# A change to a kernel

A Trainium2 kernel in raw Bass. Each change is traced through the code before it is run; then its result is given, and at the end why.

## The inputs

From the reference program:

~~~python
D_MODEL = 2048
BATCH = 1
SEQ = 256
DEPTH = 2
CHUNK = 64
D_MIX = D_MODEL
N_MIXERS = 4
GROUP_W = D_MIX // N_MIXERS
LRU_HEADS = 4
LRU_BLOCK = GROUP_W // LRU_HEADS
LRU_CONV = 4
LRU_C = 8.0
SCONV_W = 3
GLA_HEADS = 4
GLA_DK = GROUP_W // (2 * GLA_HEADS)
GLA_DV = GROUP_W // GLA_HEADS
GLA_RANK = 16
GLA_TAU = 16.0
ATT_HEADS = 4
ATT_HD = GROUP_W // ATT_HEADS
ATT_PREV_CHUNKS = 8
ATT_BAND = ATT_PREV_CHUNKS + 1
REL_CLIP = 256
N_GROUPS = 4
EXPERTS_PER_GROUP = 4
N_EXPERTS = N_GROUPS * EXPERTS_PER_GROUP
TOP_K = 2
D_EXPERT = D_MODEL // 4
LN_EPS = 1e-5
RMS_EPS = 1e-6
DN_ALPHA = (2 * DEPTH) ** 0.25
DN_BETA = (8 * DEPTH) ** -0.25
IN_SPLITS = (GROUP_W, GROUP_W,
             GROUP_W, GROUP_W, GROUP_W,
             GLA_HEADS * GLA_DK, GLA_HEADS * GLA_DK, GROUP_W, GROUP_W, GLA_RANK,
             GROUP_W, GROUP_W, GROUP_W)
D_IN = sum(IN_SPLITS)
SPLIT_POINTS = tuple(int(p) for p in np.cumsum(IN_SPLITS)[:-1])
~~~

The reference program's inputs, by name, type and shape:

~~~text
x: float32 [1, 256, 2048]
ln0_g: float32 [2048]
ln0_b: float32 [2048]
w_in: float32 [2, 2048, 5648]
conv_a_w: float32 [2, 4, 512]
conv_a_b: float32 [2, 512]
lru_wa: float32 [2, 4, 128, 128]
lru_ba: float32 [2, 512]
lru_wx: float32 [2, 4, 128, 128]
lru_bx: float32 [2, 512]
lru_lam: float32 [2, 512]
conv_b_w: float32 [2, 3, 512]
gla_wa2: float32 [2, 16, 256]
gla_ba2: float32 [2, 256]
gla_norm_w: float32 [2, 512]
att_rel_bias: float32 [2, 4, 513]
w_out: float32 [2, 2048, 2048]
ln1_g: float32 [2, 2048]
ln1_b: float32 [2, 2048]
w_rg: float32 [2, 2048, 4]
b_rg: float32 [2, 4]
w_re: float32 [2, 2048, 16]
b_re: float32 [2, 16]
w_gate: float32 [2, 16, 2048, 512]
w_up: float32 [2, 16, 2048, 512]
w_down: float32 [2, 16, 512, 2048]
ln2_g: float32 [2, 2048]
ln2_b: float32 [2, 2048]
~~~

## The kernel

This version passes the check below. Parts that the changes do not touch are left out, as marked.

~~~python
from contextlib import ExitStack
import numpy as np
import concourse.bass as bass
from concourse import mybir
F32 = mybir.dt.float32
I32 = mybir.dt.int32
U32 = mybir.dt.uint32
ALU = mybir.AluOpType
ACT = mybir.ActivationFunctionType
AX = mybir.AxisListType
P = 128
BLK = 64
KB = 256
SLOTS = 3
HALVES = 2 * SLOTS
BIG = 3.0e38
NEG = -1.0e30
W_IN = [("dq", 4112), ("dk", 4624), ("dv", 5136), ("cqk", 2560), ("cv", 3072), ("cg", 3584),
        ("ax", 0), ("ag", 512), ("bc", 1536), ("bh", 2048), ("bb", 1024)]
C_A = 4096
RANK = 16
ROWS = {"conv_a_w": (0, 16), "conv_a_b": (16, 4), "lru_ba": (20, 4), "lru_bx": (24, 4), "lru_lam": (28, 4),
        "conv_b_w": (32, 12), "gla_ba2": (44, 2), "gla_norm_w": (46, 4)}
NROWS = 50
class Signal:
    def __init__(self, sem, per_layer):
        self.sem, self.per_layer = sem, per_layer
    def at(self, layer, k):
        return layer * self.per_layer + k
def trunk(nc, x, ln0_g, ln0_b, w_in, conv_a_w, conv_a_b, lru_wa, lru_ba, lru_wx, lru_bx, lru_lam, conv_b_w,
          gla_wa2, gla_ba2, gla_norm_w, att_rel_bias, w_out, ln1_g, ln1_b, w_rg, b_rg, w_re, b_re,
          w_gate, w_up, w_down, ln2_g, ln2_b, out):
    _, T, D = x.shape
    L, E = w_gate.shape[0], w_gate.shape[1]
    F = w_gate.shape[3]
    KD = D // P
    KF = F // P
    NT = T // P
    CH = 64
    NC = T // CH
    HEADS = 4
    G = w_rg.shape[2]
    NR = G + E
    S = 2 * T
    SP_ = S + BLK
    N_IN = len(W_IN)
    N_OUT = D // 512
    FIRST_E = N_IN + N_OUT
    PER_SLOT = (FIRST_E + 3 * E) // SLOTS
    assert (FIRST_E + 3 * E) % SLOTS == 0 and FIRST_E % SLOTS == 0 and T == 256 and D == 2048 and F == 512
    ALPHA = float((2 * L) ** 0.25)
    LN_EPS, RMS_EPS = 1e-5, 1e-6
    LRU_C, TAU = 8.0, 16.0
    ctx = ExitStack()
    with ctx:
        def sb(name, shape, dt=F32):
            return ctx.enter_context(nc.sbuf_tensor(name, shape, dt))
        def semaphore(name):
            return ctx.enter_context(nc.semaphore(name))
        def signal(name, per_layer):
            return Signal(semaphore(name), per_layer)
        ring = sb("ring", [P, SLOTS, KD * 512])
        h = sb("h", [P, NT, D])
        arena = sb("arena", [P, 88 * KB])
        def area(kib, words):
            return arena[:, kib * KB:kib * KB + words]
        def unit(kib):
            return area(kib, 1024)
        def blocks(ap, n):
            return ap.rearrange("p (b t) -> p b t", b=n)
        hT = area(0, KD * T).rearrange("p (k t) -> p k t", k=KD)
        mixT = area(16, KD * T).rearrange("p (k t) -> p k t", k=KD)
        a_qT, a_kT, a_v, a_H = unit(32), unit(36), unit(40), unit(44)
        a_P = blocks(area(48, HEADS * 384), HEADS)
        a_PT = blocks(area(54, HEADS * 384), HEADS)
        c_qk, c_v, c_g = unit(60), unit(64), unit(68)
        c_bcum, c_t1 = area(72, 512), area(74, 512)
        c_qd, c_ki, c_ke = area(76, 512), area(78, 512), area(80, 512)
        c_aT = area(82, T)[0:RANK, :]
        c_wa2 = area(83, 256)[0:RANK, :]
        c_wca = area(84, KD * RANK).rearrange("p (k r) -> p k r", k=KD)
        c_keT = area(86, 512).rearrange("p (t c) -> p t c", t=NT)
        c_scT = blocks(unit(32), 8)
        c_state = area(36, 3 * 256).rearrange("p (n b v) -> p n b v", n=3, b=2)
        c_sq, c_rs = unit(44), unit(48)
        r_x, r_g, r_u, r_r, r_i = unit(52), unit(56), unit(60), unit(40), unit(76)
        r_w = area(80, 1024).rearrange("p (m h j) -> p m h j", m=2, h=HEADS)
        r_t = unit(32)
        b_c, b_h, b_cv, b_p = unit(64), unit(68), unit(72), unit(36)
        gb1 = area(72, 2 * D).rearrange("p (m n) -> p m n", m=2)
        xgT = area(0, KD * SP_).rearrange("p (k s) -> p k s", k=KD)
        yT = area(36, KD * SP_).rearrange("p (k s) -> p k s", k=KD)
        ySort = area(0, 4 * D).rearrange("p (b n) -> p b n", b=4)
        hot = area(36, 2 * S).rearrange("p (t s) -> p t s", t=NT)
        hotw = area(40, 2 * S).rearrange("p (t s) -> p t s", t=NT)
        xe = area(72, KD * BLK).rearrange("p (k s) -> p k s", k=KD)
        hmid = area(76, KF * BLK).rearrange("p (f s) -> p f s", f=KF)
        sgate = area(77, KF * BLK).rearrange("p (f s) -> p f s", f=KF)
        pw = area(78, 4 * T).rearrange("p (b t) -> p b t", b=4)
        gb2 = area(56, 2 * D).rearrange("p (m n) -> p m n", m=2)
        par_rows = area(32, P)
        ident, ones, before, anti = sb("ident", [P, P]), sb("ones", [P, P]), sb("before", [P, P]), sb("anti", [P, P])
        causal = sb("causal", [P, P])
        lo_row, hi_row = sb("lo_row", [1, P]), sb("hi_row", [1, P])
        par = sb("par", [P, L, NROWS])
        cs, csn = sb("cs", [P, L, 4]), sb("csn", [P, L, 4])
        cur, cur_cs = sb("cur", [P, NROWS]), sb("cur_cs", [P, 2, 4])
        cur_ln = sb("cur_ln", [P, 2, 2, KD])
        sp = sb("sp", [P, 4, L * 4])
        lnc = sb("lnc", [P, 1 + 2 * L, 2, KD])
        wr = area(52, KD * NR).rearrange("p (k n) -> p k n", k=KD)
        br = area(54, NR)
        desc = sb("desc", [P, 4])
        slot_iota = sb("slot_iota", [P, S], mybir.dt.int16)
# ... lines 115 to 119 left out
        def small(at, shape):
            n = int(np.prod(shape))
            ap = arena[:, 48 * KB + at:48 * KB + at + n]
            if len(shape) == 2:
                return ap.rearrange("p (a b) -> p a b", b=shape[1])
            return ap.rearrange("p (a b c) -> p a b c", b=shape[1], c=shape[2])
# ... lines 126 to 131 left out
        M = small(192, (3, NT, 16))
# ... lines 133 to 137 left out
        ps = ctx.enter_context(nc.psum_tensor("ps", [P, 8, 512], F32))
        def banks(b, n):
            return ps[:, b:b + n, :].rearrange("p b n -> p (b n)")
        def slab(slot):
            return ring[:, slot, :].rearrange("p (k n) -> p k n", k=KD)
        def slab_down(slot):
            return ring[:, slot, :].rearrange("p (k n) -> p k n", k=KF)
        slab_loaded = [[semaphore(f"slab_loaded_{s}{i}") for i in range(2)] for s in range(SLOTS)]
        half_used = semaphore("half_used")
        x_loaded, par_loaded, lnc_loaded = semaphore("x_loaded"), semaphore("par_loaded"), semaphore("lnc_loaded")
# ... lines 148 to 150 left out
        gb0_loaded = semaphore("gb0_loaded")
        gb1_loaded, gb2_loaded = signal("gb1_loaded", 32), signal("gb2_loaded", 32)
        stored = semaphore("stored")
        consts = semaphore("consts")
        par_T, par_ready = semaphore("par_T"), semaphore("par_ready")
        sp_in, sp_exp, cs_ready = semaphore("sp_in"), semaphore("sp_exp"), semaphore("cs_ready")
        var_ready, std_ready, xn_ready = (semaphore(n) for n in ("var_ready", "std_ready", "xn_ready"))
        xnT_done, hT_act, hT_dve = (semaphore(n) for n in ("xnT_done", "hT_act", "hT_dve"))
        h_ready = semaphore("h_ready")
# ... lines 160 to 165 left out
            signal(n, 1) for n in ("ca_done", "ca_evac", "la_done", "la_abs", "la_ln", "bc_ready"))
        exps_ready, qk_ready, bl_ready, dec_ready = (signal(n, 1) for n in ("exps_ready", "qk_ready", "bl_ready", "dec_ready"))
        ke_T, ke_evac, gsc_done, gsc_evac = (signal(n, 1) for n in ("ke_T", "ke_evac", "gsc_done", "gsc_evac"))
        kv_done, state_ready, go_done, sq_ready, ms_done, ms_sqrt, gla_done = (
            signal(n, 1) for n in ("kv_done", "state_ready", "go_done", "sq_ready", "ms_done", "ms_sqrt", "gla_done"))
        u_ready, gates_done, sig_ready, at_ready, om_ready, mult_ready, lru_done, gates_free = (
            signal(n, 1) for n in ("u_ready", "gates_done", "sig_ready", "at_ready", "om_ready", "mult_ready",
                                   "lru_done", "gates_free"))
        mixb_ready = signal("mixb_ready", 2)
        logits_done, ex_in, ex_ready, m_ready, ranks_done, tab_ready, hot_ready = (
            signal(n, 1) for n in ("logits_done", "ex_in", "ex_ready", "m_ready", "ranks_done", "tab_ready", "hot_ready"))
        pwT_done, pw_ready = (signal(n, 1) for n in ("pwT_done", "pw_ready"))
        cur_ready = semaphore("cur_ready")
        gath_done = signal("gath_done", KD)
        gath_act, gath_dve = signal("gath_act", KD // 2), signal("gath_dve", KD // 2)
        xe_ready, gu_done, sg_ready, hm_ready, y_done, y_evac = (
            semaphore(n) for n in ("xe_ready", "gu_done", "sg_ready", "hm_ready", "y_done", "y_evac"))
        yS_done = signal("yS_done", 16)
        yS_act, yS_dve = signal("yS_act", 8), signal("yS_dve", 8)
        sc_done, ffn_add = signal("sc_done", 2 * N_OUT), signal("ffn_add", 2 * N_OUT)
        block = ctx.enter_context(nc.Block())
        def expert_row(eng, row, e):
            hi = {0: S, 1: T // BLK, 2: 4096}[row]
            return eng.value_load(tabi[0:1, row, bass.ds(e, 1)], min_val=1 if row == 1 else 0, max_val=hi)
        def bank_order(head):
            return (head % 2) * 2 + head // 2
        def block_start(first, j):
            return nc.s_assert_within(first + j * BLK, 0, S, skip_runtime_bounds_check_because=
                                      "a block starts at or before its expert's last slot")
        @block.sync
        def _(sp_eng):
            eng = sp_eng
            def load(l, slab_index, slot, halves):
                eng.wait_ge(half_used, l * (2 * (FIRST_E + 3 * E)) + (2 * slab_index + 2))
                for i, (dst, src) in enumerate(halves):
                    eng.dma_start(dst, src()).then_inc(slab_loaded[slot][i], 16)
            eng.dma_start(h[:], x[0].rearrange("(t p) n -> p t n", p=P)).then_inc(x_loaded, 16)
            with eng.Fori(0, L) as l:
                for s, (_, c0) in enumerate(W_IN):
                    src = w_in[bass.ds(l, 1), :, c0:c0 + 512].rearrange("o (p k) n -> p (o k) n", k=KD)
                    eng.wait_ge(half_used, l * (2 * (FIRST_E + 3 * E)) + (2 * s + 2))
                    for i in (1, 0):
                        eng.dma_start(slab(s % SLOTS)[:, 8 * i:8 * i + 8, :], src[:, 8 * i:8 * i + 8, :]
                                      ).then_inc(slab_loaded[s % SLOTS][i], 16)
                for c in range(N_OUT):
                    s = N_IN + c
                    src = w_out[bass.ds(l, 1), :, c * 512:c * 512 + 512].rearrange("o (k p) n -> p (o k) n", p=P)
                    load(l, s, s % SLOTS, [(slab(s % SLOTS)[:, 8 * i:8 * i + 8, :], lambda i=i: src[:, 8 * i:8 * i + 8, :])
                                           for i in range(2)])
                with eng.Fori(0, E) as e:
                    for m, w in enumerate((w_gate, w_up)):
                        src = w.rearrange("l e d f -> (l e) d f")[bass.ds(l * E + e, 1)].rearrange(
                            "o (p k) n -> p (o k) n", k=KD)
                        load(l, FIRST_E + 3 * e + m, m, [(slab(m)[:, 8 * i:8 * i + 8, :], lambda i=i: src[:, 8 * i:8 * i + 8, :])
                                                         for i in range(2)])
                    src = w_down.rearrange("l e f d -> (l e) f d")[bass.ds(l * E + e, 1)].rearrange(
                        "o (k p) n -> p (o k) n", p=P)
                    load(l, FIRST_E + 3 * e + 2, 2, [(slab_down(2)[:, 2 * i:2 * i + 2, :], lambda i=i: src[:, 2 * i:2 * i + 2, :])
                                                     for i in range(2)])
            eng.wait_ge(h_ready, NT * (1 + 2 * L))
            eng.dma_start(out[0].rearrange("(t p) n -> p t n", p=P), h[:]).then_inc(stored, 16)
            eng.wait_ge(stored, 16)
        @block.gpsimd
        def _(eng):
            for t in (ident, before, anti, lo_row, hi_row):
                eng.memset(t[:], 0.0)
            eng.memset(causal[:], 1.0)
            eng.memset(ones[:], 1.0)
            eng.memset(carry[:], 0.0)
            eng.drain()
            eng.memset(lo_row[:, 0:CH], NEG)
            eng.memset(hi_row[:, CH:P], 1.0)
            eng.affine_select(out=ident[:], in_=ident[:], compare_op=ALU.not_equal, fill=1.0, base=0,
                              pattern=[[-1, P]], channel_multiplier=1)
            eng.affine_select(out=anti[:], in_=anti[:], compare_op=ALU.not_equal, fill=1.0, base=-(P - 1),
# ... lines 241 to 245 left out
            eng.iota(slot_iota[:], pattern=[[1, S]], base=0, channel_multiplier=0,
                     allow_small_or_imprecise_dtypes=True)
            eng.iota(desc[:], pattern=[[-1, 4]], base=4, channel_multiplier=0,
                     allow_small_or_imprecise_dtypes=True)
            eng.drain()
            eng.affine_select(out=causal[:, CH:P], in_=causal[:, CH:P], compare_op=ALU.is_ge, fill=0.0, base=-CH,
                              pattern=[[0, CH]], channel_multiplier=1).then_inc(consts, 1)
            def affine_h(gb_loaded, gb_value, gb, read_done, read_value, before_last=()):
                eng.wait_ge(gb_loaded, gb_value)
                eng.wait_ge(read_done, read_value)
                for t in range(NT):
                    eng.tensor_tensor(h[:, t, :], h[:, t, :], gb[:, 0, :], ALU.mult)
                eng.drain()
                for sem, value in before_last:
                    eng.wait_ge(sem, value)
                for t in range(NT):
                    eng.tensor_tensor(h[:, t, :], h[:, t, :], gb[:, 1, :], ALU.add).then_inc(h_ready, 1)
            affine_h(gb0_loaded, 32, gb2, xnT_done, 8)
            with eng.Fori(0, L) as l:
# ... lines 265 to 268 left out
                with eng.Fori(0, E) as e:
                    first, n, g0 = expert_row(eng, 0, e), expert_row(eng, 1, e), expert_row(eng, 2, e)
                    with eng.Fori(0, n) as j:
                        eng.wait_ge(gu_done, g0 + j + 1)
                        eng.tensor_copy(xe, xgT[:, :, bass.ds(block_start(first, j), BLK)]).then_inc(xe_ready, 1)
                affine_h(gb2_loaded.sem, gb2_loaded.at(l, 32), gb2, xnT_done, (2 * l + 3) * 8)
        def norm_T_dyn(eng, l, second):
            eng.wait_ge(var_ready, 2 * l + 2 + second)
            eng.activation(rstd[:, :, 0], rstd[:, :, 1], ACT.Sqrt).then_inc(std_ready, 1)
            for c in range(0, 8, 2):
                eng.wait_ge(xnT_done, (2 * l + 1 + second) * 8 + c + 1)
                for k in (2 * c, 2 * c + 1):
                    last = eng.activation(hT[:, k, :], ps[:, c, (k % 2) * T:(k % 2) * T + T], ACT.Identity,
                                          bias=cur_ln[:, second, 1, k:k + 1],
                                          scale=cur_ln[:, second, 0, k:k + 1])
                last.then_inc(hT_act, 1)
        @block.scalar
        def _(eng):
# ... lines 287 to 302 left out
            for m, v in enumerate((ln0_g, ln0_b)):
                eng.dma_start(gb2[:, m, :], v.rearrange("(o n) -> o n", o=1).to_broadcast([P, D])).then_inc(gb0_loaded, 16)
            eng.drain().then_inc(y_evac, 1)
            eng.wait_ge(sp_in, 1)
            eng.activation(sp[:, 1, :], sp[:, 1, :], ACT.Exp).then_inc(sp_exp, 1)
            def norm_T(n, which, base):
                eng.wait_ge(var_ready, base + 1)
                eng.activation(rstd[:, :, 0], rstd[:, :, 1], ACT.Sqrt).then_inc(std_ready, 1)
                for c in range(0, 8, 2):
                    eng.wait_ge(xnT_done, base * 8 + c + 1)
                    for k in (2 * c, 2 * c + 1):
                        last = eng.activation(hT[:, k, :], ps[:, c, (k % 2) * T:(k % 2) * T + T], ACT.Identity,
                                              bias=lnc[:, which, 1, k:k + 1], scale=lnc[:, which, 0, k:k + 1])
                    last.then_inc(hT_act, 1)
            eng.wait_ge(lnc_loaded, 16 * 2 * (1 + 2 * L))
            norm_T(0, 0, 0)
            with eng.Fori(0, L) as l:
                eng.wait_ge(h_ready, (2 * l + 1) * NT)
                for m in range(1):
                    rb = att_rel_bias[bass.ds(l, 1)]
                    src = bass.AP(tensor=rb.tensor, offset=rb.offset + P + 1,
                                  ap=[[1, P], [att_rel_bias.shape[2], HEADS], [1, T]])
                    eng.dma_start(blocks(a_H, HEADS), src).then_inc(small_loaded.sem, 16)
                eng.dma_start(c_wa2, gla_wa2[bass.ds(l, 1)].rearrange("o r c -> (o r) c")).then_inc(small_loaded.sem, 16)
                eng.dma_start(c_wca, w_in[bass.ds(l, 1), :, C_A:C_A + RANK].rearrange("o (p k) n -> p (o k) n", k=KD)
                              ).then_inc(small_loaded.sem, 16)
                dest = {"dq": a_qT, "dk": a_kT, "dv": a_v, "cqk": c_qk, "cv": c_v, "cg": c_g, "ax": r_x, "ag": r_g,
                        "bc": b_c, "bh": b_h}
                def evacuate(s, func=ACT.Copy, scale=1.0):
                    d = dest[W_IN[s][0]]
                    for i in range(2):
                        eng.wait_ge(acc_full.sem, acc_full.at(l, 2 * s + i + 1))
                        eng.activation(d[:, i * 512:i * 512 + 512], ps[:, i, :], func, scale=scale
                                       ).then_inc(z_evac.sem, 1)
# ... lines 337 to 348 left out
                eng.wait_ge(att_pT.sem, att_pT.at(l, 1))
                eng.activation(a_PT, ps[:, 2:6, 0:384], ACT.Copy).then_inc(att_pTs.sem, 1)
                eng.wait_ge(ca_done.sem, ca_done.at(l, 1))
                eng.activation(c_aT, ps[0:RANK, 6, 0:T], ACT.Copy).then_inc(ca_evac.sem, 1)
                evacuate(5, ACT.Silu)
                eng.wait_ge(att_o.sem, att_o.at(l, 1))
# ... lines 355 to 367 left out
                eng.wait_ge(ke_T.sem, ke_T.at(l, 1))
                eng.activation(c_keT.rearrange("p t c -> p (t c)"), ps[:, 3, :], ACT.Copy).then_inc(ke_evac.sem, 1)
                evacuate(7, ACT.Gelu_apprx_tanh)
                eng.wait_ge(go_done.sem, go_done.at(l, 1))
                eng.activation(c_sq, banks(4, 2), ACT.Square).then_inc(sq_ready.sem, 1)
                for m, w in enumerate((lru_wa, lru_wx)):
                    eng.dma_start(r_w[:, m, :, :], w[bass.ds(l, 1)].rearrange("o h i j -> i (o h) j")
                                  ).then_inc(lru_loaded.sem, 16)
                eng.wait_ge(ms_done.sem, ms_done.at(l, 1))
                eng.activation(c_rs, banks(2, 2), ACT.Identity, bias=RMS_EPS, scale=1.0 / P)
                eng.drain()
                eng.activation(c_rs, c_rs, ACT.Sqrt).then_inc(ms_sqrt.sem, 1)
# ... lines 380 to 382 left out
                eng.wait_ge(gates_done.sem, gates_done.at(l, 1))
                for m, (dst, name) in enumerate(((r_r, "lru_ba"), (r_i, "lru_bx"))):
                    for b in range(4):
                        col = ROWS[name][0] + b
                        last = eng.activation(dst[:, b * T:b * T + T], banks(2 + 4 * m, 2)[:, b * T:b * T + T],
                                              ACT.Sigmoid, bias=cur[:, col:col + 1])
                last.then_inc(gates_free.sem, 1)
# ... lines 390 to 402 left out
                eng.wait_ge(lru_done.sem, lru_done.at(l, 1))
                for m, v in enumerate((ln1_g, ln1_b)):
                    eng.dma_start(gb1[:, m, :], v[bass.ds(l, 1)].to_broadcast([P, D])).then_inc(gb1_loaded.sem, 16)
                eng.dma_start(wr[:, :, 0:G], w_rg[bass.ds(l, 1)].rearrange("o (p k) g -> p (o k) g", k=KD)
                              ).then_inc(router_loaded.sem, 16)
                eng.dma_start(wr[:, :, G:NR], w_re[bass.ds(l, 1)].rearrange("o (p k) g -> p (o k) g", k=KD)
                              ).then_inc(router_loaded.sem, 16)
                eng.dma_start(br[:, 0:G], b_rg[bass.ds(l, 1)].to_broadcast([P, G])).then_inc(router_loaded.sem, 16)
                eng.dma_start(br[:, G:NR], b_re[bass.ds(l, 1)].to_broadcast([P, E])).then_inc(router_loaded.sem, 16)
                norm_T_dyn(eng, l, 0)
                eng.wait_ge(ex_in.sem, ex_in.at(l, 1))
                eng.activation(ex, ex, ACT.Exp).then_inc(ex_ready.sem, 1)
                for k in range(0, KD, 2):
                    eng.wait_ge(gath_done.sem, gath_done.at(l, k + 1))
                    eng.activation(xgT[:, k, 0:S], ps[:, k % 8, :], ACT.Identity,
                                   bias=cur_ln[:, 0, 1, k:k + 1], scale=cur_ln[:, 0, 0, k:k + 1]
                                   ).then_inc(gath_act.sem, 1)
                eng.wait_ge(pwT_done.sem, pwT_done.at(l, 1))
                eng.wait_ge(h_ready, (2 * l + 2) * NT)
                eng.activation(pw.rearrange("p b t -> p (b t)"), banks(6, 2), ACT.Copy).then_inc(pw_ready.sem, 1)
                with eng.Fori(0, E) as e:
                    first, n, g0 = expert_row(eng, 0, e), expert_row(eng, 1, e), expert_row(eng, 2, e)
                    with eng.Fori(0, n) as j:
                        eng.wait_ge(gu_done, g0 + j + 2)
                        eng.activation(sgate.rearrange("p f s -> p (f s)"), ps[:, 0, 0:KF * BLK], ACT.Silu
                                       ).then_inc(sg_ready, 1)
                        eng.wait_ge(y_done, g0 + j + 1)
                        eng.activation(yT[:, :, bass.ds(block_start(first, j), BLK)],
                                       banks(2, 2).rearrange("p (k s) -> p k s", k=KD), ACT.Copy).then_inc(y_evac, 1)
                for c in range(0, 16, 2):
                    eng.wait_ge(yS_done.sem, yS_done.at(l, c + 1))
                    eng.activation(ySort[:, c // 4, (c % 4) * 512:(c % 4) * 512 + 512], ps[:, c % 8, :], ACT.Copy
                                   ).then_inc(yS_act.sem, 1)
                eng.wait_ge(yS_done.sem, yS_done.at(l, 16))
                for m, v in enumerate((ln2_g, ln2_b)):
                    eng.dma_start(gb2[:, m, :], v[bass.ds(l, 1)].to_broadcast([P, D])).then_inc(gb2_loaded.sem, 16)
                norm_T_dyn(eng, l, 1)
        @block.tensor
        def _(eng):
            def turn(n):
                eng.wait_ge(xn_ready, (n + 1) * NT)
                for c in range(8):
                    for k in (2 * c, 2 * c + 1):
                        for t in range(NT):
                            o = (k % 2) * T + t * P
                            last = eng.transpose(ps[:, c, o:o + P], h[:, t, k:D:KD], ident[:])
                    last.then_inc(xnT_done, 1)
            eng.wait_ge(consts, 1)
            eng.wait_ge(par_loaded, 16 * 8 * L)
            eng.transpose(ps[:, 0, 0:L * NROWS], par_rows[0:L * NROWS, :], ident[0:L * NROWS, 0:L * NROWS]
                          ).then_inc(par_T, 1)
            eng.wait_ge(par_ready, 1)
            turn(0)
            eng.drain().then_inc(half_used, HALVES)
            eng.drain().then_inc(gu_done, 1)
            def project(l, s, token_major):
                slot = s % SLOTS
                w = slab(slot)
                n_load = l * PER_SLOT + s // SLOTS + 1
                eng.wait_ge(slab_loaded[slot][0], 16 * n_load)
                eng.wait_ge(slab_loaded[slot][1], 16 * n_load)
                for i in range(2):
                    if s >= 1:
# ... lines 466 to 477 left out
            def release():
                eng.drain().then_inc(half_used, 2)
            with eng.Fori(0, L) as l:
                eng.wait_ge(hT_act, (2 * l + 1) * 4)
# ... lines 482 to 488 left out
                for hd in range(HEADS):
                    for t in range(NT):
                        for sbk in range(t + 1):
                            o = ps[:, 2 + hd, (t + sbk) * P:(t + sbk) * P + P]
                            eng.matmul(o, qT[:, hd, t * P:t * P + P], kT[:, hd, sbk * P:sbk * P + P], start=True, stop=False)
                            last = eng.matmul(o, band[:, hd, (t - sbk) * P:(t - sbk) * P + P], anti[:],
                                              start=False, stop=(sbk < t))
                            if sbk == t:
                                last = eng.matmul(o, lo_row[:], hi_row[:], start=False, stop=True)
# ... lines 498 to 575 left out
                for m in range(2):
                    for b in range(4):
                        last = eng.matmul(banks(2 + 4 * m, 2)[:, b * T:b * T + T], r_w[:, m, b, :],
                                          r_u[:, b * T:b * T + T], start=True, stop=True)
                last.then_inc(gates_done.sem, 1)
                project(l, 9, False)
                release()
                project(l, 10, False)
                release()
                eng.wait_ge(att_done.sem, att_done.at(l, 1))
# ... lines 586 to 588 left out
                for c in range(N_OUT):
                    s = N_IN + c
                    n_load = l * PER_SLOT + s // SLOTS + 1
                    eng.wait_ge(slab_loaded[s % SLOTS][0], 16 * n_load)
                    eng.wait_ge(slab_loaded[s % SLOTS][1], 16 * n_load)
                    for t in range(NT):
                        if c == 0:
                            eng.wait_ge(mixb_ready.sem, mixb_ready.at(l, 2))
                        else:
                            eng.wait_ge(res_add.sem, res_add.at(l, 2 * c - 1 + t))
                        for i, k in enumerate(order):
                            last = eng.matmul(ps[:, t, :], mixT[:, k, t * P:t * P + P], slab(s % SLOTS)[:, k, :],
                                              start=(i == 0), stop=(i == KD - 1))
                        last.then_inc(acc_full.sem, 1)
# ... lines 603 to 612 left out
                eng.wait_ge(m_ready.sem, m_ready.at(l, 1))
                eng.matmul(ps[:, 1, 0:16], before[:], M[:, 2, 0, :], start=True, stop=True)
                eng.matmul(ps[:, 1, 16:32], ones[:], M[:, 2, 0, :], start=True, stop=False)
                eng.matmul(ps[:, 1, 16:32], before[:], M[:, 2, 1, :], start=False, stop=True)
                eng.matmul(ps[:, 1, 32:48], ones[:], M[:, 2, 0, :], start=True, stop=False)
                eng.matmul(ps[:, 1, 32:48], ones[:], M[:, 2, 1, :], start=False, stop=True).then_inc(ranks_done.sem, 1)
                eng.wait_ge(hot_ready.sem, hot_ready.at(l, 1))
                for k in range(KD):
                    if k >= 8:
                        if k % 2 == 0:
                            eng.wait_ge(gath_act.sem, gath_act.at(l, (k - 8) // 2 + 1))
                        else:
                            eng.wait_ge(gath_dve.sem, gath_dve.at(l, (k - 8) // 2 + 1))
                    for t in range(NT):
                        last = eng.matmul(ps[:, k % 8, :], h[:, t, k:D:KD], hot[:, t, :], start=(t == 0), stop=(t == NT - 1))
                    last.then_inc(gath_done.sem, 1)
                eng.wait_ge(gath_act.sem, gath_act.at(l, 8))
                eng.wait_ge(gath_dve.sem, gath_dve.at(l, 8))
                for sbk in range(4):
                    for t in range(NT):
                        last = eng.transpose(banks(6, 2)[:, sbk * T + t * P:sbk * T + t * P + P],
                                             hotw[:, t, sbk * P:sbk * P + P], ident[:])
                last.then_inc(pwT_done.sem, 1)
                def expert_block(g, last_block):
                    eng.wait_ge(xe_ready, g + 1)
                    for m in range(2):
                        for f in range(KF):
                            for k in range(KD):
                                last = eng.matmul(ps[:, 0, (m * KF + f) * BLK:(m * KF + f + 1) * BLK],
                                                  slab(m)[:, k, f * P:f * P + P], xe[:, k, :],
                                                  start=(k == 0), stop=(k == KD - 1))
                        if m == 1:
                            last.then_inc(gu_done, 1)
                        if last_block:
                            release()
                    eng.wait_ge(hm_ready, g + 1)
                    eng.wait_ge(y_evac, g + 1)
                    for d in range(KD):
                        for f in range(KF):
                            last = eng.matmul(banks(2, 2)[:, d * BLK:d * BLK + BLK], slab_down(2)[:, f, d * P:d * P + P],
                                              hmid[:, f, :], start=(f == 0), stop=(f == KF - 1))
                    last.then_inc(y_done, 1)
                    if last_block:
                        release()
                with eng.Fori(0, E) as e:
                    n, g0 = expert_row(eng, 1, e), expert_row(eng, 2, e)
                    for slot in range(SLOTS):
                        for i in range(2):
                            eng.wait_ge(slab_loaded[slot][i], 16 * (l * PER_SLOT + FIRST_E // SLOTS + e + 1))
                    with eng.If(n > 1):
                        with eng.Fori(0, n - 1) as j:
                            expert_block(g0 + j, False)
                    expert_block(g0 + n - 1, True)
                n, g0 = expert_row(eng, 1, E - 1), expert_row(eng, 2, E - 1)
                eng.wait_ge(y_evac, g0 + n + 1)
                for c in range(16):
                    if c >= 8:
                        if c % 2 == 0:
                            eng.wait_ge(yS_act.sem, yS_act.at(l, (c - 8) // 2 + 1))
                        else:
                            eng.wait_ge(yS_dve.sem, yS_dve.at(l, (c - 8) // 2 + 1))
                    for q in range(4):
                        last = eng.transpose(ps[:, c % 8, q * P:q * P + P],
                                             yT[:, (c % 4) * 4 + q, (c // 4) * P:(c // 4) * P + P], ident[:])
                    last.then_inc(yS_done.sem, 1)
                eng.wait_ge(yS_act.sem, yS_act.at(l, 8))
                eng.wait_ge(yS_dve.sem, yS_dve.at(l, 8))
                eng.wait_ge(pw_ready.sem, pw_ready.at(l, 1))
# ... lines 681 to 688 left out
        def _(eng):
            def tt(o, a, b, op):
                return eng.tensor_tensor(o, a, b, op)
            def ts(o, a, s1, s2, op0, op1=None):
                return eng.tensor_scalar(o, a, s1, s2, op0, op1) if op1 is not None else eng.tensor_scalar(o, a, s1, None, op0)
# ... lines 694 to 713 left out
            def column(l, name, i):
                return cur[:, ROWS[name][0] + i:ROWS[name][0] + i + 1]
# ... lines 716 to 719 left out
            s0, s1, s2, s3 = (sp[:, i, :].rearrange("p (l b) -> p l b", l=L) for i in range(4))
            ts(s0, lam, -1.0, 0.0, ALU.mult, ALU.max)
            eng.scalar_tensor_tensor(s1, lam, -1.0, lam, ALU.mult, ALU.min).then_inc(sp_in, 1)
            eng.wait_ge(sp_exp, 1)
# ... lines 724 to 747 left out
            with eng.Fori(0, L) as l:
# ... lines 749 to 751 left out
                eng.tensor_copy(cur_cs[:, 1, :], csn[:, bass.ds(l, 1), :].rearrange("p o r -> p (o r)"))
                eng.tensor_copy(cur_ln[:], lnc[:, bass.ds(2 * l + 1, 2), :, :]).then_inc(cur_ready, 1)
                eng.wait_ge(att_scores.sem, att_scores.at(l, 1))
                eng.tensor_reduce(nmax[:, 0, :], ps[:, 2:6, 0:P], AX.X, ALU.max, negate=True)
                eng.tensor_reduce(nmax[:, 1, :], ps[:, 2:6, P:384], AX.X, ALU.max, negate=True).then_inc(att_max.sem, 1)
                eng.wait_ge(att_exp.sem, att_exp.at(l, 1))
                eng.reciprocal(rsum[:], rsum[:])
# ... lines 759 to 869 left out
                eng.drain()
                def first_of(dst, vals, top):
                    eng.tensor_reduce(top, vals, AX.X, ALU.max)
                    eng.drain()
                    tt(rk, vals, top.to_broadcast([P, NT, 4]), ALU.is_equal)
                    eng.drain()
                    tt(rk, rk, desc[:].rearrange("p (o n) -> p o n", o=1).to_broadcast([P, NT, 4]), ALU.mult)
                    eng.drain()
                    eng.tensor_reduce(rkm, rk, AX.X, ALU.max)
                    eng.drain()
                    tt(dst, rk, rkm.to_broadcast([P, NT, 4]), ALU.is_equal)
                    eng.drain()
# ... lines 882 to 910 left out
                eng.drain()
                ts(tab[:, 1, :], tab[:, 0, :], float(BLK), 1.0, ALU.is_gt, ALU.add)
                for lim in range(2 * BLK, T, BLK):
                    eng.drain()
                    eng.scalar_tensor_tensor(tab[:, 1, :], tab[:, 0, :], float(lim), tab[:, 1, :], ALU.is_gt, ALU.add)
# ... lines 916 to 940 left out
                eng.memset(xgT[:, :, S:SP_], 0.0)
                ht = area(46, 512)
                for t in range(NT):
                    ts(hotw[:, t, :], slot_iota[:], pos12[:, 0, t, :], wts[:, 0, t, :], ALU.is_equal, ALU.mult)
                    ts(ht, slot_iota[:], pos12[:, 1, t, :], wts[:, 1, t, :], ALU.is_equal, ALU.mult)
                    eng.drain()
                    tt(hotw[:, t, :], hotw[:, t, :], ht, ALU.add)
                    eng.drain()
                for k in range(1, KD, 2):
                    eng.wait_ge(gath_done.sem, gath_done.at(l, k + 1))
                    ts(xgT[:, k, 0:S], ps[:, k % 8, :], cur_ln[:, 0, 0, k:k + 1],
                       cur_ln[:, 0, 1, k:k + 1], ALU.mult, ALU.add).then_inc(gath_dve.sem, 1)
                with eng.Fori(0, E) as e:
                    n, g0 = expert_row(eng, 1, e), expert_row(eng, 2, e)
                    with eng.Fori(0, n) as j:
                        eng.wait_ge(sg_ready, g0 + j + 1)
                        tt(hmid.rearrange("p f s -> p (f s)"), sgate.rearrange("p f s -> p (f s)"),
                           ps[:, 0, KF * BLK:2 * KF * BLK], ALU.mult).then_inc(hm_ready, 1)
                for c in range(1, 16, 2):
                    eng.wait_ge(yS_done.sem, yS_done.at(l, c + 1))
                    eng.tensor_copy(ySort[:, c // 4, (c % 4) * 512:(c % 4) * 512 + 512], ps[:, c % 8, :]
                                    ).then_inc(yS_dve.sem, 1)
                eng.wait_ge(h_ready, (2 * l + 2) * NT)
                for c in range(N_OUT):
                    for t in range(NT):
                        eng.wait_ge(sc_done.sem, sc_done.at(l, 2 * c + t + 1))
                        sl = h[:, t, c * 512:c * 512 + 512]
                        eng.scalar_tensor_tensor(sl, sl, ALPHA, ps[:, 2 * c + t, :], ALU.mult, ALU.add)
                eng.drain()
                norm(2 * l + 2, cur_ln[:, 1])
                eng.drain()
_INS = ['x', 'ln0_g', 'ln0_b', 'w_in', 'conv_a_w', 'conv_a_b', 'lru_wa', 'lru_ba', 'lru_wx', 'lru_bx', 'lru_lam',
        'conv_b_w', 'gla_wa2', 'gla_ba2', 'gla_norm_w', 'att_rel_bias', 'w_out', 'ln1_g', 'ln1_b', 'w_rg', 'b_rg',
        'w_re', 'b_re', 'w_gate', 'w_up', 'w_down', 'ln2_g', 'ln2_b']
def kernel(**inputs):
    import numpy as _np
    import concourse.bacc as _bacc
    from concourse import mybir as _mybir
    from concourse.bass_utils import run_bass_kernel_spmd as _run
    nc = _bacc.Bacc("TRN2", target_bir_lowering=False, num_devices=1)
    arrays, args = {}, []
    for name in _INS:
        a = _np.ascontiguousarray(inputs[name])
        arrays[f"in_{name}_dram"] = a
        args.append(nc.dram_tensor(f"in_{name}_dram", a.shape, _mybir.dt.from_np(a.dtype), kind="ExternalInput").ap())
    args.append(nc.dram_tensor("out_0_dram", inputs["x"].shape, _mybir.dt.float32, kind="ExternalOutput").ap())
# ... lines 987 to 990 left out
~~~

## The check

Each version is built for the chip and then run in the instruction-level simulator with its race detector on. The run must end, and the outputs must be finite and agree with the reference within bounds. A version can fail by a data race, a semaphore race, a deadlock, NaN or inf, wrong values, a read of memory that it has not written, or a refusal by the build. The simulator fills memory that was never written with NaN and refuses most reads of bytes that still belong to an earlier tile.

## Change 1, to the kernel above

~~~diff
--- before.py
+++ after.py
@@ -94,8 +94,9 @@
         hot = area(36, 2 * S).rearrange("p (t s) -> p t s", t=NT)
         hotw = area(40, 2 * S).rearrange("p (t s) -> p t s", t=NT)
         xe = area(72, KD * BLK).rearrange("p (k s) -> p k s", k=KD)
-        hmid = area(76, KF * BLK).rearrange("p (f s) -> p f s", f=KF)
-        sgate = area(77, KF * BLK).rearrange("p (f s) -> p f s", f=KF)
+        hmid, sgate = area(76, 256), area(77, 256)
+        hmT = area(82, 2 * P).rearrange("p (q n) -> p q n", q=2)
+        yraw = area(83, 1024)
         pw = area(78, 4 * T).rearrange("p (b t) -> p b t", b=4)
         gb2 = area(56, 2 * D).rearrange("p (m n) -> p m n", m=2)
         par_rows = area(32, P)
@@ -178,8 +179,9 @@
         cur_ready = semaphore("cur_ready")
         gath_done = signal("gath_done", KD)
         gath_act, gath_dve = signal("gath_act", KD // 2), signal("gath_dve", KD // 2)
-        xe_ready, gu_done, sg_ready, hm_ready, y_done, y_evac = (
-            semaphore(n) for n in ("xe_ready", "gu_done", "sg_ready", "hm_ready", "y_done", "y_evac"))
+        xe_ready, gu_done, sg_ready, hm_ready, hmT_done, hmT_ready, y_done, yraw_ready, yt_done, y_evac = (
+            semaphore(n) for n in ("xe_ready", "gu_done", "sg_ready", "hm_ready", "hmT_done", "hmT_ready", "y_done",
+                                   "yraw_ready", "yt_done", "y_evac"))
         yS_done = signal("yS_done", 16)
         yS_act, yS_dve = signal("yS_act", 8), signal("yS_dve", 8)
         sc_done, ffn_add = signal("sc_done", 2 * N_OUT), signal("ffn_add", 2 * N_OUT)
@@ -213,11 +215,13 @@
                     load(l, s, s % SLOTS, [(slab(s % SLOTS)[:, 8 * i:8 * i + 8, :], lambda i=i: src[:, 8 * i:8 * i + 8, :])
                                            for i in range(2)])
                 with eng.Fori(0, E) as e:
-                    for m, w in enumerate((w_gate, w_up)):
-                        src = w.rearrange("l e d f -> (l e) d f")[bass.ds(l * E + e, 1)].rearrange(
-                            "o (p k) n -> p (o k) n", k=KD)
-                        load(l, FIRST_E + 3 * e + m, m, [(slab(m)[:, 8 * i:8 * i + 8, :], lambda i=i: src[:, 8 * i:8 * i + 8, :])
-                                                         for i in range(2)])
+                    eng.wait_ge(half_used, l * (2 * (FIRST_E + 3 * E)) + 2 * (FIRST_E + 3 * e + 1) + 2)
+                    for i in range(2):
+                        for m, w in enumerate((w_gate, w_up)):
+                            src = w.rearrange("l e d f -> (l e) d f")[bass.ds(l * E + e, 1)].rearrange(
+                                "o (p k) n -> p (o k) n", k=KD)
+                            eng.dma_start(slab(m)[:, 8 * i:8 * i + 8, :], src[:, 8 * i:8 * i + 8, :]
+                                          ).then_inc(slab_loaded[m][i], 16)
                     src = w_down.rearrange("l e f d -> (l e) f d")[bass.ds(l * E + e, 1)].rearrange(
                         "o (k p) n -> p (o k) n", p=P)
                     load(l, FIRST_E + 3 * e + 2, 2, [(slab_down(2)[:, 2 * i:2 * i + 2, :], lambda i=i: src[:, 2 * i:2 * i + 2, :])
@@ -424,11 +428,18 @@
                     first, n, g0 = expert_row(eng, 0, e), expert_row(eng, 1, e), expert_row(eng, 2, e)
                     with eng.Fori(0, n) as j:
                         eng.wait_ge(gu_done, g0 + j + 2)
-                        eng.activation(sgate.rearrange("p f s -> p (f s)"), ps[:, 0, 0:KF * BLK], ACT.Silu
-                                       ).then_inc(sg_ready, 1)
+                        eng.activation(sgate, ps[:, 0, 0:256], ACT.Silu).then_inc(sg_ready, 1)
+                        eng.wait_ge(hmT_done, g0 + j + 1)
+                        eng.activation(hmT.rearrange("p q n -> p (q n)"), ps[:, 1, 0:256], ACT.Copy
+                                       ).then_inc(hmT_ready, 1)
                         eng.wait_ge(y_done, g0 + j + 1)
-                        eng.activation(yT[:, :, bass.ds(block_start(first, j), BLK)],
-                                       banks(2, 2).rearrange("p (k s) -> p k s", k=KD), ACT.Copy).then_inc(y_evac, 1)
+                        eng.activation(yraw, banks(2, 2), ACT.Copy).then_inc(yraw_ready, 1)
+                        eng.wait_ge(yt_done, g0 + j + 1)
+                        dst = yT.rearrange("p (i c q) s -> p c i q s", i=2, c=2)
+                        src = banks(4, 2).rearrange("p (i q c s) -> p c i q s", i=2, q=4, c=2)
+                        for c in range(2):
+                            last = eng.activation(dst[:, c, :, :, bass.ds(block_start(first, j), BLK)], src[:, c], ACT.Copy)
+                        last.then_inc(y_evac, 1)
                 for c in range(0, 16, 2):
                     eng.wait_ge(yS_done.sem, yS_done.at(l, c + 1))
                     eng.activation(ySort[:, c // 4, (c % 4) * 512:(c % 4) * 512 + 512], ps[:, c % 8, :], ACT.Copy
@@ -633,36 +644,48 @@
                         last = eng.transpose(banks(6, 2)[:, sbk * T + t * P:sbk * T + t * P + P],
                                              hotw[:, t, sbk * P:sbk * P + P], ident[:])
                 last.then_inc(pwT_done.sem, 1)
-                def expert_block(g, last_block):
+                def expert_block(g, e, last_block):
+                    n_load = l * PER_SLOT + FIRST_E // SLOTS + e + 1
                     eng.wait_ge(xe_ready, g + 1)
-                    for m in range(2):
-                        for f in range(KF):
-                            for k in range(KD):
-                                last = eng.matmul(ps[:, 0, (m * KF + f) * BLK:(m * KF + f + 1) * BLK],
-                                                  slab(m)[:, k, f * P:f * P + P], xe[:, k, :],
+                    for i in range(2):
+                        eng.wait_ge(slab_loaded[0][i], 16 * n_load)
+                        eng.wait_ge(slab_loaded[1][i], 16 * n_load)
+                        for k in range(8 * i, 8 * i + 8):
+                            for c in range(2):
+                                last = eng.matmul(ps[64 * c:64 * c + BLK, 0, :], xe[:, k, :],
+                                                  ring[:, 0:2, k * 512 + c * 256:k * 512 + c * 256 + 256],
                                                   start=(k == 0), stop=(k == KD - 1))
-                        if m == 1:
+                        if i == 1:
                             last.then_inc(gu_done, 1)
                         if last_block:
                             release()
                     eng.wait_ge(hm_ready, g + 1)
-                    eng.wait_ge(y_evac, g + 1)
-                    for d in range(KD):
-                        for f in range(KF):
-                            last = eng.matmul(banks(2, 2)[:, d * BLK:d * BLK + BLK], slab_down(2)[:, f, d * P:d * P + P],
-                                              hmid[:, f, :], start=(f == 0), stop=(f == KF - 1))
+                    for q in range(2):
+                        last = eng.transpose(ps[:, 1, q * P:q * P + P], hmid[:, q * P:q * P + P], ident[:])
+                    last.then_inc(hmT_done, 1)
+                    eng.wait_ge(hmT_ready, g + 1)
+                    for f in range(KF):
+                        if f % 2 == 0:
+                            eng.wait_ge(slab_loaded[2][f // 2], 16 * n_load)
+                        for ch in range(4):
+                            r0 = 64 * (ch % 2)
+                            last = eng.matmul(ps[r0:r0 + BLK, 2 + ch // 2, :], hmT[:, f % 2, 64 * (f // 2):64 * (f // 2) + BLK],
+                                              slab_down(2)[:, f, ch * 512:ch * 512 + 512],
+                                              start=(f == 0), stop=(f == KF - 1))
                     last.then_inc(y_done, 1)
                     if last_block:
                         release()
+                    eng.wait_ge(yraw_ready, g + 1)
+                    eng.wait_ge(y_evac, g + 1)
+                    for q in range(8):
+                        last = eng.transpose(banks(4, 2)[:, q * P:q * P + P], yraw[:, q * P:q * P + P], ident[:])
+                    last.then_inc(yt_done, 1)
                 with eng.Fori(0, E) as e:
                     n, g0 = expert_row(eng, 1, e), expert_row(eng, 2, e)
-                    for slot in range(SLOTS):
-                        for i in range(2):
-                            eng.wait_ge(slab_loaded[slot][i], 16 * (l * PER_SLOT + FIRST_E // SLOTS + e + 1))
                     with eng.If(n > 1):
                         with eng.Fori(0, n - 1) as j:
-                            expert_block(g0 + j, False)
-                    expert_block(g0 + n - 1, True)
+                            expert_block(g0 + j, e, False)
+                    expert_block(g0 + n - 1, e, True)
                 n, g0 = expert_row(eng, 1, E - 1), expert_row(eng, 2, E - 1)
                 eng.wait_ge(y_evac, g0 + n + 1)
                 for c in range(16):
@@ -954,8 +977,7 @@
                     n, g0 = expert_row(eng, 1, e), expert_row(eng, 2, e)
                     with eng.Fori(0, n) as j:
                         eng.wait_ge(sg_ready, g0 + j + 1)
-                        tt(hmid.rearrange("p f s -> p (f s)"), sgate.rearrange("p f s -> p (f s)"),
-                           ps[:, 0, KF * BLK:2 * KF * BLK], ALU.mult).then_inc(hm_ready, 1)
+                        tt(hmid, sgate, ps[:, 0, 256:512], ALU.mult).then_inc(hm_ready, 1)
                 for c in range(1, 16, 2):
                     eng.wait_ge(yS_done.sem, yS_done.at(l, c + 1))
                     eng.tensor_copy(ySort[:, c // 4, (c % 4) * 512:(c % 4) * 512 + 512], ps[:, c % 8, :]
~~~

### Trace

1. Diff by hunk.
- Arena: `hmid`, `sgate` become flat 256-word areas at 76 and 77; `hmT` sits at 82 (256 words), `yraw` at 83 (1024 words).
- Semaphores: `hmT_done`, `hmT_ready`, `yraw_ready`, `yt_done` are added.
- Sync: gate and up loads share one `half_used` wait, and their halves interleave into slots 0 and 1.
- Scalar: Silu from bank 0, copy of bank 1 to `hmT`, banks 2-3 to `yraw`, banks 4-5 to `yT` in two instructions.
- Tensor: `expert_block` is rewritten with token-stationary matmuls at partitions 0 and 64, loads awaited per half, and `release()` per half `i`. The wait on all slabs is removed.
- Vector: the multiply uses flat operands.

2. Space. `xe` is 72-76, `hmid` 76, `sgate` 77, `pw` 78-82, `hmT` 82-83, `yraw` 83-87, within the 88 arena units. `yT` is 16*576 = 9216 words, 36-72. `gb1` at 72-88 overlaps them, but its last use comes in the affine step, which adds to `h_ready`. Scalar waits `h_ready, (2 * l + 2) * NT` before writing `pw`, hence before `hmT` and `yraw`. No overlap is live.

3. Does the gate/up layout agree with its readers? For half c, lhsT `xe[:, k, :]` gives 64 rows at 64c, and the rhs `ring[:, 0:2, k*512 + c*256 ...]` is 2x256 = 512 columns, one bank. Gate lands in columns 0:256, up in 256:512. k runs 0..15 with start at k=0. The two c groups occupy quadrants 0-1 and 2-3. The Trainium skill's page "PSUM — Partial Sum Buffer" clears written bits per bank and per written quadrant, so the second `start` leaves the first group alone. Silu and the multiply then cover all 128 rows.

4. Is the transposed hidden index right? Transposing columns q*128 gives hmT[feature, q, 64c+s]. Feature tile f = 2c+q, so `hmT[:, f % 2, 64 * (f // 2)...]` picks f=0: q0,c0; f=1: q1,c0; f=3: q1,c1. This agrees with `slab_down(2)[:, f, ...]`.

5. Is the y order right? ch=0..3 go to rows 0, 64, 0, 64 and banks 2, 2, 3, 3. Transposing q=5 (i=1, q'=1) yields columns `(i q c s)`, with model tile (2i+c)*4+q'. `dst` splits k as `(i c q)`, the same number. Each activation has a partition dim and three free dims. The values agree.

6. Are bank and buffer reuses ordered between blocks? Bank 0 is next written after PE has waited `hm_ready, g + 1`, which follows the Silu and the multiply. Bank 1 follows `hmT_ready, g + 1`. Banks 2-3 follow `yraw_ready, g + 1`. Banks 4-5 need the prior `yT` copy: `y_evac` starts at 1, so g=0 passes and g=1 needs the copy of block 0. `hmT` is rewritten after the next `hmT_done`, and `yraw` after the next `y_done`. Both are later PE completions, and matmuls complete in program order. `hmid` is rewritten after `sg_ready`, itself after the next `gu_done`. `c == 0` for `last` in the `yT` pair raises no issue, since both instructions run on scalar's FIFO and the count is raised on the second. All of these are closed.

7. Load counts. n_load = l*PER_SLOT + FIRST_E//SLOTS + e + 1. FIRST_E = 11+4 = 15, E = 16, total slabs 63, PER_SLOT 21. For l=0, e=0 it is 6: five earlier loads in each slot, plus this one. That is correct for each of the six semaphores. Slot 2's half f//2 is awaited at f=0 and f=2, so the removed wait has a replacement.

8. Now `half_used`. It starts at HALVES = 6, and every slab adds 2 on release. The shared load wait for e is 2*(15+3e+1)+2. At e=1 this is 2*19+2 = 40. After all of layer 0's first 15 slabs the count is 36; expert 0's two i releases bring 38 then 40. Reaching 40 needs both halves read, so gate/up reloads among experts are ordered. Down at e=1 waits 2*20+2 = 42, which is expert 0's final release.

9. What did the first of those releases mean before, and who still relies on it? Previously it came after m=0, when all of slot 0 was consumed. Now it comes after i=0, when k 0..7 of slots 0 and 1 are consumed and k 8..15 of both are not. Inside the expert loop nobody waits for that intermediate value. After the loop, the sync engine enters l=1 at `for s, (_, c0) in enumerate(W_IN)` with the unchanged wait `l * (2 * (FIRST_E + 3 * E)) + (2 * s + 2)`: for s=0 this is 126+2 = 128.

10. Count at the end of layer 0: 6 + 2*62 = 130 after expert 15's i=1 release, 132 after its down release. Before expert 15 it is 6 + 2*60 = 126. Its i=0 release therefore makes exactly 128. The sync engine has already issued expert 15's loads: gate/up needed 2*(15+45+1)+2 = 124, down needed 2*62+2 = 126. Thus at 128 it issues `for i in (1, 0)`, half 1 first, into `slab(0)[:, 8:16, :]`.

11. Does anything hold that DMA behind the i=1 matmuls? PE next runs `wait_ge(slab_loaded[0][1], ...)`, `wait_ge(slab_loaded[1][1], ...)`, then reads `ring[:, 0:2, k * 512 ...]` for k=8..15, which includes slot 0 half 1. Their completion is reported at the earliest in `gu_done` and the i=1 release (130). Sync waits for neither before the s=0 DMA. The new W_IN write and PE's reads of the same bytes are unordered.

12. The gate half 1 load of expert 15 may also still be in flight at 128, since i=0 only awaited half 0. DMAs on one queue are not ordered in their writes, by the Trainium skill's page "DMA: Bandwidth & Descriptors". So two DMAs write the same bytes unordered, and both increment `slab_loaded[0][1]`, letting PE's wait at 16*21 mix increments. This semaphore hazard is a companion of the same early release.

13. s=1 waits 130, after both halves are read, and s=2 waits 132; these are ordered. The fault sits only at s=0 on the layer turn, which L=2 always reaches. `last_block` is True for expert 15's final block on any routing, because `expert_block(g0 + n - 1, e, True)` is unconditional.

14. Left-out lines of `project` concern the consumer in layer 1 and add no wait to the sync queue, whose whole body is printed.

15. Weighing: layout, arena and PSUM handshakes hold. The certain fault is the W_IN s=0 load at `half_used` 128 against PE reads of slot 0 half 1. The mixed count on `slab_loaded[0][1]` is second. The forecast is a data race on the ring; stale or wrong weights would be its effect.

Verdict before the run: it fails with a data race (chance of passing: 6 in 100).

### Result

The version failed with a data race.

~~~text
RaceCondition: Single-core race (core 0)
WRITE(ring) without proper synchronization with prior op WRITE(ring) that updates slab_loaded_01 to 336, but this WRITE only waited on slab_loaded_01 >= 320. Both are SDMA packets (numbered per (queue, engine) ring, over the whole run, in the order their producers registered them): prior is packets on HWDGE queue of SP (qSPDynamicHW) engines 0,1,2,3,4,5,6,7,8,9,10,11,12,13,14,15 (#123 on engine 0); current is packets on HWDGE queue of SP (qSPDynamicHW) engines 0,1,2,3,4,5,6,7,8,9,10,11,12,13,14,15 (#127 on engine 0): same ring (engine 0), but no packet from #123 up to (not including) #127 carr [cut]
Prior Instruction I-285 :  SP DMACopy out=[dt.float32@ring_set+4096:[[24576, 128], [1, 4096]], R64[SP_bcreg0_lo:SP_bcreg0_hi]] in=[dt.float32@in_w_gate_dram_set:R[SP_tmp_283][[8192, 128], [1, 4096]], R64[SP_bcreg0_lo:SP_bcreg0_hi]] queue=qSPDynamicHW mode=Copy oob_is_err=True cce_op=AluOpType.bypass single_packet=False ant_dge_precooked=True  update:S[slab_loaded_01]+=16
Current Instruction I-69 :  SP DMACopy out=[dt.float32@ring_set+4096:[[24576, 128], [512, 8], [1, 512]], R64[SP_bcreg0_lo:SP_bcreg0_hi]] in=[dt.float32@in_w_in_dram_set:R[SP_tmp_67][[90368, 128], [5648, 8], [1, 512]], R64[SP_bcreg0_lo:SP_bcreg0_hi]] queue=qSPDynamicHW mode=Copy oob_is_err=True cce_op=AluOpType.bypass single_packet=False ant_dge_precooked=True  update:S[slab_loaded_01]+=16
~~~

## Trying a fix

Steps 10 to 12 found it: at `half_used` 128 the layer-1 W_IN load (I-69) overwrites slot 0 half 1 while expert 15's gate load (I-285), raising `slab_loaded_01` from 320 to 336, is unawaited. The s=0 load must wait for 130, the release after both halves.

~~~diff
--- before.py
+++ after.py
@@ -206,5 +206,5 @@
                 for s, (_, c0) in enumerate(W_IN):
                     src = w_in[bass.ds(l, 1), :, c0:c0 + 512].rearrange("o (p k) n -> p (o k) n", k=KD)
-                    eng.wait_ge(half_used, l * (2 * (FIRST_E + 3 * E)) + (2 * s + 2))
+                    eng.wait_ge(half_used, l * (2 * (FIRST_E + 3 * E)) + max(2 * s + 2, 4))
                     for i in (1, 0):
                         eng.dma_start(slab(s % SLOTS)[:, 8 * i:8 * i + 8, :], src[:, 8 * i:8 * i + 8, :]
~~~

At 130 the PE has awaited both gate halves and drained its reads of slots 0 and 1, so the s=0 writes and increments are ordered. In layer 0 the wait for 4 is met by the initial 6, and s=1 already waits for 130 in layer 1, so no deadlock arises. The interleaved loads and early releases stay. The remaining risk is a fault hidden by the first, in the new block's layout or handshakes, which appear closed. Chance of passing: 90 in 100.

The patched version passed the check.

The run confirms that waiting for 130 removes the reported race and that no other fault the check can see lay behind it; the patched version was not run on a chip. The patch cures the fault. It gives up only the start at 128 of layer 1's load into slot 0 half 0, whose old bytes have been read by then. The interleaved loads and per-half releases stay, and no other printed wait needs mending.

## Why change 1 failed

Where a counter alone orders a reload, the reload needs a count that certifies the last read of its bytes. In the original kernel, the first release followed all `m == 0` matmuls, behind a wait for all six slab halves, so it certified slot 0 whole. A chip could be harmed: the Trainium skill's page "DMA: Bandwidth & Descriptors" lets a later DMA finish writing first, and the k 8..15 matmuls still need those weights. Not run there.

The trace in hindsight. The forecast of a data race on the ring was right. Step 10 decided it, with the release that meets the unchanged s=0 wait exactly, and step 12 named the reported pair. Step 15 ranked the tensor engine's reads first, whereas the message names two writes; the read overlap follows from the same early release. Step 2 on `gb1` and step 8's count of 36 rest partly on left-out lines. The passing run of the patched version supports the closed layout and PSUM steps under the simulator.

To carry over. When a change alters what a shared counter's intermediate increment certifies, recompute every wait on that counter, including unchanged ones in the next loop or layer, and list which loads and reads precede the exact value awaited.
